# Opening phase of the trunk: preload slots, TensorE filler and issue order, pool-mixer square sums, and the matching ScalarE and VectorE sequences

A Trainium2 kernel in raw Bass, reviewed for correctness before it was run.

## The reference

~~~python
import math
import jax, jax.numpy as jnp
from jax import lax
import numpy as np
D_MODEL = 1024
BATCH = 1
SEQ = 512
DEPTH = 2
GRID_W = 64
CTX_LEN = 256
N_MIXERS = 4
KIND_POOL = 0
KIND_CONV = 1
KIND_MLA = 2
KIND_DIFF = 3
ATTN_KINDS = (KIND_MLA, KIND_DIFF)
Q_BLOCK = 128
ROPE_BASE = 10000.0
NORM_EPS = 1e-6
D_FF = 4 * D_MODEL
POOL_WINDOWS = (2, 4, 8, 16)
POOL_GROUP = D_MODEL // len(POOL_WINDOWS)
CONV_WIDTH = 3
MLA_HEADS = D_MODEL // 128
MLA_NOPE = 128
MLA_ROPE = 64
MLA_V = 128
MLA_Q_LORA = 3 * D_MODEL // 8
MLA_KV_LORA = D_MODEL // 4
MLA_SCALE = (MLA_NOPE + MLA_ROPE) ** -0.5
DIFF_HEADS = D_MODEL // 128
DIFF_HEAD_DIM = D_MODEL // (2 * DIFF_HEADS)
DIFF_SCALE = DIFF_HEAD_DIM ** -0.5
kernel_name = "hybrid_interleaved_diffusion_trunk"
def rms_norm(x, g):
    xf = x.astype(jnp.float32)
    y = xf * lax.rsqrt(jnp.mean(xf * xf, axis=-1, keepdims=True) + NORM_EPS)
    return (y * g.astype(jnp.float32)).astype(x.dtype)
def modulate(h, shift, scale):
    return h * (1.0 + scale) + shift
def axial_rope_tables(rows, rot_dim):
    t = jnp.arange(rows * GRID_W)
    row = (t // GRID_W).astype(jnp.float32)
    col = (t % GRID_W).astype(jnp.float32)
    n = rot_dim // 2
    inv_freq = ROPE_BASE ** (-jnp.arange(0, n, 2, dtype=jnp.float32) / n)
    def table(pos):
        ang = pos[:, None] * inv_freq[None, :]
        ang = jnp.concatenate([ang, ang], axis=-1)
        return (jnp.cos(ang), jnp.sin(ang))
    return table(row) + table(col)
def _rotate(x, cos, sin):
    half = x.shape[-1] // 2
    x1, x2 = x[..., :half], x[..., half:]
    return x * cos + jnp.concatenate([-x2, x1], axis=-1) * sin
def apply_axial_rope(x, rope):
    cos_r, sin_r, cos_c, sin_c = rope
    extra = x.ndim - 3
    def bc(t):
        return t.reshape((1, t.shape[0]) + (1,) * extra + (t.shape[1],))
    n = x.shape[-1] // 2
    xf = x.astype(jnp.float32)
    out = jnp.concatenate([_rotate(xf[..., :n], bc(cos_r), bc(sin_r)),
                           _rotate(xf[..., n:], bc(cos_c), bc(sin_c))], axis=-1)
    return out.astype(x.dtype)
def sweep_query_blocks(fn, *qs):
    b, length = qs[0].shape[:2]
    nb = length // Q_BLOCK
    blocks = tuple(jnp.moveaxis(q.reshape((b, nb, Q_BLOCK) + q.shape[2:]), 1, 0) for q in qs)
    out = lax.map(lambda blk: fn(*blk), blocks)
    return jnp.moveaxis(out, 0, 1).reshape((b, length) + out.shape[3:])
def pool_mixer(h, w_grp, scale):
    b, length, _ = h.shape
    hf = h.astype(jnp.float32)
    cs = jnp.concatenate([jnp.zeros_like(hf[:, :1]), jnp.cumsum(hf, axis=1)], axis=1)
    t = jnp.arange(length)
    parts = []
    for g, w in enumerate(POOL_WINDOWS):
        lo = w // 2
        hi = w - 1 - lo
        start = jnp.clip(t - lo, 0, length)
        end = jnp.clip(t + hi + 1, 0, length)
        sl = slice(g * POOL_GROUP, (g + 1) * POOL_GROUP)
        csg = cs[..., sl]
        win_sum = jnp.take(csg, end, axis=1) - jnp.take(csg, start, axis=1)
        count = (end - start).astype(jnp.float32)[None, :, None]
        parts.append(win_sum / count - hf[..., sl])
    d = jnp.stack(parts, axis=2).astype(h.dtype)
    y = jnp.einsum('blgc,gcd->blgd', d, w_grp).reshape(b, length, D_MODEL)
    return y * scale
def short_conv_mixer(h, w_in, conv_w, w_out):
    length = h.shape[1]
    b_gate, c_gate, v = jnp.split(h @ w_in, 3, axis=-1)
    u = c_gate * v
    pad = CONV_WIDTH // 2
    up = jnp.pad(u, ((0, 0), (pad, pad), (0, 0)))
    z = up[:, 0:length] * conv_w[0]
    for k in range(1, CONV_WIDTH):
        z = z + up[:, k:k + length] * conv_w[k]
    return (b_gate * z) @ w_out
def mla_mixer(h, hc, w_down, g_q, g_kv, w_uq, w_ukv, w_o, rope, need_ctx):
    def parse_q(a_q, rot):
        cq = rms_norm(a_q, g_q)
        q = (cq @ w_uq).reshape(a_q.shape[:2] + (MLA_HEADS, MLA_NOPE + MLA_ROPE))
        qn, qr = q[..., :MLA_NOPE], q[..., MLA_NOPE:]
        if rot is not None:
            qr = apply_axial_rope(qr, rot)
        return qn, qr
    def parse_kv(a_kv, rot):
        ckv = rms_norm(a_kv[..., :MLA_KV_LORA], g_kv)
        kr = a_kv[..., MLA_KV_LORA:]
        if rot is not None:
            kr = apply_axial_rope(kr, rot)
        kv = (ckv @ w_ukv).reshape(a_kv.shape[:2] + (MLA_HEADS, MLA_NOPE + MLA_V))
        return kv[..., :MLA_NOPE], kr, kv[..., MLA_NOPE:]
    def attend(qn, qr, kn, kr, v):
        def blk(qn_b, qr_b):
            s = (jnp.einsum('bqhd,bkhd->bhqk', qn_b, kn, preferred_element_type=jnp.float32)
                 + jnp.einsum('bqhr,bkr->bhqk', qr_b, kr, preferred_element_type=jnp.float32)) * MLA_SCALE
            p = jax.nn.softmax(s, axis=-1).astype(v.dtype)
            return jnp.einsum('bhqk,bkhd->bqhd', p, v)
        o = sweep_query_blocks(blk, qn, qr)
        return o.reshape(o.shape[:2] + (MLA_HEADS * MLA_V,)) @ w_o
    a = h @ w_down
    qn, qr = parse_q(a[..., :MLA_Q_LORA], rope)
    kn, kr, v = parse_kv(a[..., MLA_Q_LORA:], rope)
    if need_ctx:
        ac = hc @ w_down
        qn_c, qr_c = parse_q(ac[..., :MLA_Q_LORA], None)
        kn_c, kr_c, v_c = parse_kv(ac[..., MLA_Q_LORA:], None)
    else:
        kn_c, kr_c, v_c = parse_kv(hc @ w_down[:, MLA_Q_LORA:], None)
    y = attend(qn, qr, jnp.concatenate([kn, kn_c], axis=1), jnp.concatenate([kr, kr_c], axis=1),
               jnp.concatenate([v, v_c], axis=1))
    yc = attend(qn_c, qr_c, kn_c, kr_c, v_c) if need_ctx else None
    return y, yc
def diff_mixer(h, hc, w_qkv, lam_vecs, g_subln, w_o, lam_init, rope, need_ctx):
    lv = lam_vecs.astype(jnp.float32)
    lam = jnp.exp(jnp.sum(lv[0] * lv[1])) - jnp.exp(jnp.sum(lv[2] * lv[3])) + lam_init
    def heads_qk(t):
        return t.reshape(t.shape[:2] + (DIFF_HEADS, 2, DIFF_HEAD_DIM))
    def heads_v(t):
        return t.reshape(t.shape[:2] + (DIFF_HEADS, 2 * DIFF_HEAD_DIM))
    def attend(q, k, v):
        def blk(q_b):
            s = jnp.einsum('bqhjd,bkhjd->bhjqk', q_b, k, preferred_element_type=jnp.float32) * DIFF_SCALE
            p = jax.nn.softmax(s, axis=-1)
            a = p[:, :, 0] - lam * p[:, :, 1]
            return jnp.einsum('bhqk,bkhd->bqhd', a.astype(v.dtype), v)
        o = sweep_query_blocks(blk, q)
        o = rms_norm(o, g_subln) * (1.0 - lam_init)
        return o.reshape(o.shape[:2] + (D_MODEL,)) @ w_o
    q, k, v = jnp.split(h @ w_qkv, 3, axis=-1)
    q = apply_axial_rope(heads_qk(q), rope)
    k = apply_axial_rope(heads_qk(k), rope)
    v = heads_v(v)
    if need_ctx:
        qc, kc, vc = jnp.split(hc @ w_qkv, 3, axis=-1)
        qc = heads_qk(qc)
    else:
        kc, vc = jnp.split(hc @ w_qkv[:, D_MODEL:], 2, axis=-1)
    kc, vc = heads_qk(kc), heads_v(vc)
    y = attend(q, jnp.concatenate([k, kc], axis=1), jnp.concatenate([v, vc], axis=1))
    yc = attend(qc, kc, vc) if need_ctx else None
    return y, yc
def sqrelu_mlp(h, w1, w2):
    return jnp.square(jax.nn.relu(h @ w1)) @ w2
def setup_inputs(seed: int = 0) -> dict:
    key = jax.random.key(seed)
    k = jax.random.split(key, 24)
    def nrm(i, shape, scale):
        return jax.random.normal(k[i], shape, jnp.float32) * scale
    n_pool = len(range(KIND_POOL, DEPTH, N_MIXERS))
    n_conv = len(range(KIND_CONV, DEPTH, N_MIXERS))
    n_mla = len(range(KIND_MLA, DEPTH, N_MIXERS))
    n_diff = len(range(KIND_DIFF, DEPTH, N_MIXERS))
    D = D_MODEL
    return dict(
        x=nrm(0, (BATCH, SEQ, D), 1.0),
        c=nrm(1, (BATCH, D), 1.0),
        ctx=nrm(2, (BATCH, CTX_LEN, D), 1.0),
        c_ctx=nrm(3, (D,), 1.0),
        ada_w=nrm(4, (DEPTH, D, 6 * D), 0.5 * D ** -0.5),
        ada_b=nrm(5, (DEPTH, 6 * D), 0.02),
        norm_g=1.0 + nrm(6, (DEPTH, 4, D), 0.05),
        ffn_w1=nrm(7, (DEPTH, D, D_FF), D ** -0.5),
        ffn_w2=nrm(8, (DEPTH, D_FF, D), D_FF ** -0.5),
        pool_w=nrm(9, (n_pool, len(POOL_WINDOWS), POOL_GROUP, POOL_GROUP), POOL_GROUP ** -0.5),
        pool_scale=1.0 + nrm(10, (n_pool, D), 0.1),
        conv_in_w=nrm(11, (n_conv, D, 3 * D), D ** -0.5),
        conv_w=nrm(12, (n_conv, CONV_WIDTH, D), CONV_WIDTH ** -0.5),
        conv_out_w=nrm(13, (n_conv, D, D), D ** -0.5),
        mla_w_down=nrm(14, (n_mla, D, MLA_Q_LORA + MLA_KV_LORA + MLA_ROPE), D ** -0.5),
        mla_g_q=1.0 + nrm(15, (n_mla, MLA_Q_LORA), 0.05),
        mla_g_kv=1.0 + nrm(16, (n_mla, MLA_KV_LORA), 0.05),
        mla_w_uq=nrm(17, (n_mla, MLA_Q_LORA, MLA_HEADS * (MLA_NOPE + MLA_ROPE)), MLA_Q_LORA ** -0.5),
        mla_w_ukv=nrm(18, (n_mla, MLA_KV_LORA, MLA_HEADS * (MLA_NOPE + MLA_V)), MLA_KV_LORA ** -0.5),
        mla_w_o=nrm(19, (n_mla, MLA_HEADS * MLA_V, D), (MLA_HEADS * MLA_V) ** -0.5),
        diff_w_qkv=nrm(20, (n_diff, D, 3 * D), D ** -0.5),
        diff_lambda=nrm(21, (n_diff, 4, DIFF_HEAD_DIM), 0.1),
        diff_g_subln=1.0 + nrm(22, (n_diff, 2 * DIFF_HEAD_DIM), 0.05),
        diff_w_o=nrm(23, (n_diff, D, D), D ** -0.5),
    )
def reference(x, c, ctx, c_ctx, ada_w, ada_b, norm_g, ffn_w1, ffn_w2, pool_w, pool_scale,
              conv_in_w, conv_w, conv_out_w, mla_w_down, mla_g_q, mla_g_kv, mla_w_uq, mla_w_ukv,
              mla_w_o, diff_w_qkv, diff_lambda, diff_g_subln, diff_w_o):
    rows = x.shape[1] // GRID_W
    rope_mla = axial_rope_tables(rows, MLA_ROPE)
    rope_diff = axial_rope_tables(rows, DIFF_HEAD_DIM)
    silu_c = jax.nn.silu(c)
    silu_cc = jax.nn.silu(c_ctx)
    xc = ctx
    for i in range(DEPTH):
        kind = i % N_MIXERS
        j = i // N_MIXERS
        ctx_out = i < DEPTH - 1
        ctx_in = ctx_out or kind in ATTN_KINDS
        sh_m, sc_m, gt_m, sh_f, sc_f, gt_f = jnp.split(
            (silu_c @ ada_w[i] + ada_b[i])[:, None, :], 6, axis=-1)
        h = modulate(rms_norm(x, norm_g[i, 0]), sh_m, sc_m)
        hc = None
        if ctx_in:
            mc = jnp.split(silu_cc @ ada_w[i] + ada_b[i], 6)
            hc = modulate(rms_norm(xc, norm_g[i, 0]), mc[0], mc[1])
        if kind == KIND_POOL:
            y = pool_mixer(h, pool_w[j], pool_scale[j])
            yc = pool_mixer(hc, pool_w[j], pool_scale[j]) if ctx_out else None
        elif kind == KIND_CONV:
            y = short_conv_mixer(h, conv_in_w[j], conv_w[j], conv_out_w[j])
            yc = short_conv_mixer(hc, conv_in_w[j], conv_w[j], conv_out_w[j]) if ctx_out else None
        elif kind == KIND_MLA:
            y, yc = mla_mixer(h, hc, mla_w_down[j], mla_g_q[j], mla_g_kv[j], mla_w_uq[j],
                              mla_w_ukv[j], mla_w_o[j], rope_mla, ctx_out)
        else:
            lam_init = 0.8 - 0.6 * math.exp(-0.3 * i)
            y, yc = diff_mixer(h, hc, diff_w_qkv[j], diff_lambda[j], diff_g_subln[j], diff_w_o[j],
                               lam_init, rope_diff, ctx_out)
        x = x + gt_m * rms_norm(y, norm_g[i, 1])
        hf = modulate(rms_norm(x, norm_g[i, 2]), sh_f, sc_f)
        x = x + gt_f * rms_norm(sqrelu_mlp(hf, ffn_w1[i], ffn_w2[i]), norm_g[i, 3])
        if ctx_out:
            xc = xc + mc[2] * rms_norm(yc, norm_g[i, 1])
            hcf = modulate(rms_norm(xc, norm_g[i, 2]), mc[3], mc[4])
            xc = xc + mc[5] * rms_norm(sqrelu_mlp(hcf, ffn_w1[i], ffn_w2[i]), norm_g[i, 3])
    return x
_drawn_inputs = setup_inputs
def setup_inputs(seed=0):
    import zlib
    import numpy as np
    out = dict(_drawn_inputs(seed))
    spreads = {}
    factors = {}
    for name, (base, spread) in spreads.items():
        noise = np.random.default_rng([zlib.crc32(name.encode()), seed]).standard_normal(out[name].shape)
        drawn = base * np.exp(spread * noise) if base else spread * noise
        out[name] = __import__('jax').numpy.asarray(drawn.astype(out[name].dtype))
    for name, factor in factors.items():
        out[name] = (out[name] * factor).astype(out[name].dtype)
    return out
~~~

## The kernel before

This version passed the check below.

Parts that the change does not touch are left out, as marked.

~~~python
from contextlib import ExitStack
import concourse.bass as bass
from concourse import mybir
F32 = mybir.dt.float32
F32R = mybir.dt.float32r
ALU = mybir.AluOpType
ACT = mybir.ActivationFunctionType
P = 128
D = 1024
NC = D // P
T = 512
NT = T // P
H = D // 2
Q = D // 4
FF = 4096
EPS = 1e-6
WINDOWS = (2, 4, 8, 16)
GROUPS = len(WINDOWS)
BAND_GROUP = 2
BAND_CHUNK = 2 * BAND_GROUP
BAND = P + WINDOWS[-1]
PAD = WINDOWS[BAND_GROUP - 1] // 2
UK, UN = 4, 512
QUARTERS = 4
QF = FF // QUARTERS
SEVEN = 7
SEVENS = (QUARTERS - 1, QUARTERS)
FFN_UNITS = tuple(n * (4 + SEVEN) + 8 * (QUARTERS - n) for n in SEVENS)
POOL_U = 0
CONV_U = 1 + FFN_UNITS[0]
OUT_U = CONV_U + 12
FFN_U = (1, OUT_U + 4)
UNITS = FFN_U[1] + FFN_UNITS[1]
RAW_SLOTS, W_SLOTS = 2, 3
CV_GROUPS = (0, 1, 3, 4)
CV_COLS = (0, 256, 128, 384)
FIRST_UNITS = (FFN_U[0], CONV_U, FFN_U[1])
FFN_PAIRS = 2 * SEVENS[0] + 4
CONV_P, OUT_P = FFN_PAIRS, FFN_PAIRS + 6
FFN_P = (0, OUT_P + 2)
LAST_PAIRS = {1: (FFN_P[0] + FFN_PAIRS - 2, FFN_P[0] + FFN_PAIRS - 1), 2: (OUT_P, OUT_P + 1)}
A11, A12, R, N, Q_, S, A22 = range(SEVEN)
CHAIN = ("x", "z", "y", "x", "y", "x", "x")
CHAIN_BEFORE = (None, None, None, A11, R, N, S)
TARGET = ((0, 0, 1), (0, 0, 1), (1, 1, -1), (0, 1, -1), (0, 1, -1), (1, 1, -1), (1, 0, 1))
TARGET_NEW = (A11, R, N, A22)
PART = ((0, 0), (1, 0), None, None, (1, 1), None, (1, 0))
RING = (A11, A12, R, Q_)
X_PART = ((0, 1), (1, 1))
OP_ORDER = (A11, S, A12, R, N, Q_, A22)
READ = tuple((s, t) for s in (A11, R, A12, N, Q_, S, A22) for t in range(2))
READ_FIRST = tuple((s, t) for s, t in READ if s not in TARGET_NEW)
NEW = tuple((s, t) for s, t in READ if s in TARGET_NEW)
FFN_READS = len(READ_FIRST) + (SEVENS[0] - 1) * len(READ) + 2 * NT
READ_LAST = ((A12, Q_), (A22, S))
SHIFT_M, SCALE_M, GATE_M, SHIFT_F, SCALE_F, GATE_F = range(6)
PRE = [("m", h, kk) for h in range(2) for kk in range(4)] + [("g", 0, kk) for kk in range(4)] + [("f", h, kk) for h in range(2) for kk in range(4)]
PRE_LOADS = 4
M_SUMS, GATE_SUM, F_SUMS = (0, 1), 2, (3, 4)
SUMS_BANK = (2, 3, 2, 3, 3)
PRE_SLOTS = (4, 5, 9, 10, 0, 1, 2, 3, 6, 1, 2, 3, 1, 2, 3, 7, 8, 1, 2, 3)
LATER_SEGS = ((0, GATE_F), (1, SCALE_M), (1, SHIFT_M), (1, GATE_M), (1, SCALE_F), (1, SHIFT_F), (1, GATE_F))
ADA_SLOTS = 3
QUARTER_U = 4 + SEVEN
LATER_AT = ([FFN_U[0] + at for at in (8, 9, 10, 10)] + [FFN_U[0] + QUARTER_U + at for at in (0, 1, 1, 2)]
            + [FFN_U[0] + QUARTER_U + 3] * 2 + [FFN_U[0] + 2 * QUARTER_U + at for at in (0, 0, 1, 1, 2, 2)]
            + [FFN_U[0] + 2 * QUARTER_U + 3] * 2 + [FFN_U[0] + 3 * QUARTER_U + at for at in (0, 0, 1, 1, 2, 2)]
            + [FFN_U[0] + 3 * QUARTER_U + at for at in (3, 3, 4, 4, 5, 5)] + [CONV_U + 2] * 2
            + [CONV_U + 3 + i // 2 for i in range(16)]
            + [FFN_U[1] + at for at in (8, 9, 10, 10)] + [FFN_U[1] + QUARTER_U + at for at in (0, 1, 1, 2)])
ROW_AT_UNIT = [LATER_AT[NC * s + NC - 1] + 1 for s in range(len(LATER_SEGS))]
ROW_AT = {LATER_AT[NC * s + NC - 1] + 1: s for s in range(len(LATER_SEGS))}
V_SHIFT, V_SCALE, V_FSHIFT, V_FSCALE, V_G, V_FG, V_CONV, V_END = 0, 8, 16, 24, 32, 40, 48, 72
ADA_BANK = 2
TURN_AT = (6, 10)
BANKS = ((0, 1, 4, 5), (2, 3, 6, 7))
# ... lines 77 to 86 left out
def trunk(nc, x, c, ada_w, ada_b, norm_g, ffn_w1, ffn_w2, pool_w, pool_scale, conv_in_w, conv_w, conv_out_w, out):
    with ExitStack() as ctx:
        def sb(name, shape, dt=F32, stack=ctx):
            return stack.enter_context(nc.sbuf_tensor(name, shape, dt))
        def sem(name):
            return ctx.enter_context(nc.semaphore(name))
# ... lines 93 to 148 left out
        ps = ctx.enter_context(nc.psum_tensor("ps", [P, 8, T], F32))
        x_dram = nc.dram_tensor("x_dram", (T, D), F32, kind="Internal").ap()
        rows_dram = nc.dram_tensor("rows_dram", (len(LATER_SEGS), D), F32, kind="Internal").ap()
# ... lines 152 to 164 left out
        SH, TMP, SH_F, TMP_F, A, A_F, A_BY_W = (mod[:, i, :] for i in range(7))
# ... lines 166 to 317 left out
        def wait_unit(eng, u):
            if u == POOL_U:
                eng.wait_ge(pool_done, GROUPS)
            elif u == 2:
                eng.wait_ge(unit_done, 2)
# ... lines 323 to 342 left out
        def wait_read(eng, layer, q, s, t):
            if q == 0 and s in TARGET_NEW:
                eng.wait_ge(y_new, layer * len(NEW) + NEW.index((s, t)) + 1)
            elif q == 0:
                eng.wait_ge(y_sum, layer * FFN_READS + READ_FIRST.index((s, t)) + 1)
            else:
                eng.wait_ge(y_sum, layer * FFN_READS + len(READ_FIRST) + (q - 1) * len(READ) + READ.index((s, t)) + 1)
        def y_value(h, t):
            return FFN_READS - 2 * NT + 2 * t + h + 1
        a11, a21, a12, a22 = (ops_sum[:, i] for i in range(4))
        n_sum, r_sum, q_sum = a11, a21, a12
        HI = (ops_hi[:, 0], ops_hi[:, 2], r_hi[:, :, :], ops_hi[:, 0], ops_hi[:, 1], s_hi[:, :, :], ops_hi[:, 3])
        LO = (ops_hi[:, 1], ops_hi[:, 3], ops_lo[:, 1], ops_lo[:, 0], ops_lo[:, 2], s_lo[:, :, :], ops_lo[:, 3])
        FULL = (a11, a12, r_sum, n_sum, q_sum, s_sum[:, :, :], a22)
        def half(h):
            return slice(h * H, (h + 1) * H)
        def toks(t, n=1):
# ... lines 360 to 375 left out
        FIRST_BANK = {0: 6, 1: 7, 2: 2, 4: 0, 5: 1, 6: 4, 3: 6, 7: 7}
        FIRST_AT_ONCE, FIRST_REST = (0, 1, 2, 4, 5, 6), (3, 7)
        FIRST_COPIED = (4, 5, 7)
        END_SQUARES = ((0, 0), (1, 0), (0, 1), (1, 1), (2, 0), (3, 0), (2, 1), (3, 1))
        END_FIRST = tuple(t for t, i in END_SQUARES if i == 0)
        END_PIECES = ((0, slice(0, D)), (1, slice(0, D)), (2, half(0)), (2, half(1)), (3, half(1)), (3, half(0)))
# ... lines 382 to 384 left out
        def _(sp):
# ... lines 386 to 399 left out
            def load_pre(i):
                before = [b for b in range(i) if PRE_SLOTS[b] == PRE_SLOTS[i]]
                if before:
                    sp.wait_ge(ada_done, before[-1] + 1)
                elif PRE_SLOTS[i] == 6:
                    sp.wait_ge(w_lo_ready, 1)
# ... lines 406 to 408 left out
                rows = ada_rows(0)[:, 2 * kk:2 * kk + 2, :]
                if what == "g":
                    sp.dma_start(pre_slot(i), rows[:, :, GATE_M * D:(GATE_M + 1) * D]).then_inc(pre_in[PRE_SLOTS[i]], 16)
                else:
                    first = SHIFT_M if what == "m" else SHIFT_F
                    for s in range(2):
                        sp.dma_start(pre_slot(i)[:, :, s, :], rows[:, :, (first + s) * D + h * H:(first + s) * D + (h + 1) * H]).then_inc(pre_in[PRE_SLOTS[i]], 16)
            def load_ada(i):
                if i < ADA_SLOTS:
                    sp.wait_ge(ada_done, len(PRE))
                else:
                    sp.wait_ge(ada_used, i - ADA_SLOTS + 1)
                layer, seg = LATER_SEGS[i // NC]
                sp.dma_start(ada_raw[:, i % ADA_SLOTS, :], ada_rows(layer)[:, i % NC, seg * D:(seg + 1) * D]).then_inc(ada_in[i % ADA_SLOTS], 16)
            def load(u):
                if u in (1, 2):
                    sp.wait_ge(ada_done, 1 + max(i for i in range(len(PRE)) if PRE_SLOTS[i] == (0 if u == 1 else 6)))
                elif u > 1:
                    sp.wait_ge(w_lo_ready, slot_before(u) + 1)
                done = raw_in[raw_slot(u)]
                if u == POOL_U:
                    sp.dma_start(raw[:, 0, :].rearrange("p (g n) -> p g n", g=2 * GROUPS),
                                 pool_w[0].rearrange("g (k p) n -> p (g k) n", p=P)).then_inc(done, 16)
                elif CONV_U <= u < OUT_U:
                    g, kk = (u - CONV_U) // 2, (u - CONV_U) % 2
                    rows = conv_in_w[0, kk * UK * P:(kk + 1) * UK * P, :]
                    if g in CV_GROUPS:
                        n = CV_GROUPS.index(g) * UN // 2
                        for i in (0, 1):
                            sp.dma_start(raw_cols(u, slice(i * UN // 2, (i + 1) * UN // 2)),
                                         w_rows(rows[:, (1 + i) * D + n:(1 + i) * D + n + UN // 2])).then_inc(done, 16)
                    else:
# ... lines 441 to 461 left out
            def save_x(layer):
                if layer == 0:
                    sp.wait_ge(x1_turned, NT + len(FIRST_REST))
                    sp.wait_ge(x1_sq, NT)
                else:
# ... lines 467 to 515 left out
            for i, (t, cols) in enumerate(END_PIECES):
                sp.wait_ge(x_new, 2 * NT + i + 1)
                sp.dma_start(out[0, toks(t), cols], xs[:, t, cols]).then_inc(out_done, 16)
            sp.wait_ge(out_done, 16 * len(END_PIECES))
        @block.tensor
        def _(pe):
# ... lines 522 to 536 left out
            COLS = tuple(m * P for m in range(4))
            ALL = slice(0, T)
# ... lines 539 to 681 left out
            def add_up(i):
                pe.wait_ge(pre_in[PRE_SLOTS[i]], pre_value(i))
                n = i // PRE_LOADS
                what, _, kk = PRE[i]
                first, last = kk == 0, kk == PRE_LOADS - 1
                if first and n >= 2:
                    pe.wait_ge(cols_read, n - 1)
                if what == "g":
                    if first:
# ... lines 691 to 697 left out
                else:
                    for j in range(4):
                        mm = nc.tensor.matmul(ps[32 * j:32 * (j + 1), sums_bank(n), :], silu_wide[:, 2 * kk + j % 2, :], pre_slot(i)[:, j % 2, j // 2, :],
                                              start=first, stop=last)
                mm.then_inc(ada_done, 1)
            def stay_busy(at, times):
                for i in range(times):
                    nc.tensor.matmul(ps[:, at, 0:P], ones[:, :], ident[:, :], start=True, stop=True)
            def turn_up(n):
                pe.wait_ge(picks_step, 1)
                pe.wait_ge(ada_row, cols_value(n))
                for j in range(4):
                    mm = nc.tensor.matmul(ps[:, sums_bank(n), 2 * j:2 * j + 2], ada_row_sb[:, j * P:(j + 1) * P], pick_two[:, :], start=True, stop=True)
# ... lines 711 to 729 left out
            def window(n):
# ... lines 731 to 742 left out
                mm.then_inc(windowed, 1)
            def pool_group(g):
                pe.wait_ge(d_lo, 2 * g + 2)
                wait_pos(pe, y0_copied, g)
                for t in range(NT):
                    for kk in range(2):
# ... lines 749 to 754 left out
            def turn_first(t):
                pe.wait_ge(x1_diag, t + 1)
                pe.wait_ge(y0_gated, NT)
                pe.wait_ge(y0_copied, GROUPS)
                pe.wait_ge(pool_diff, NC)
                for c in FIRST_AT_ONCE:
# ... lines 761 to 767 left out
            def start_pairs():
# ... lines 769 to 788 left out
                add_up(17)
                pe.wait_ge(xt_copied, len(FIRST_COPIED))
                second_unit(2)
                add_up(18)
# ... lines 793 to 795 left out
                second_unit(0)
                pe.wait_ge(cols_read, cols_value(F_SUMS[1]))
                second_unit(1).then_inc(unit_done, 1)
                for u in (3, 4):
# ... lines 800 to 810 left out
            spread(pool_row)
            stay_busy(ADA_BANK + 1, 3)
            turn_x(0)
            turn_x(1)
            turn_x(2)
            turn_x(3)
            pe.wait_ge(vec_in, 16 * 5)
            pe.wait_ge(row_wide, 1)
            nc.tensor.transpose(ps[:, 0, 0:V_END], vec_rows, ident[0:V_END, 0:V_END]).then_inc(vec_turned, 1)
            pe.wait_ge(silu_ready, 1)
            add_up(0)
            window(4)
            add_up(1)
            window(5)
            add_up(2)
            window(6)
            add_up(3)
            turn_up(M_SUMS[0])
            window(7)
            add_up(4)
            need_weights(POOL_U)
            pe.wait_ge(row_wide, 1)
            pe.wait_ge(vec_ready, 1)
            pool_group(0)
            add_up(5)
            add_up(6)
            pool_group(1)
            add_up(7)
            turn_up(M_SUMS[1])
            add_up(8)
            add_up(9)
            pool_group(2)
            add_up(10)
            add_up(11)
            pool_group(3)
            spread_gate()
            add_up(12)
            add_up(13)
            stay_busy(5, 6)
            add_up(14)
            stay_busy(5, 6)
            turn_first(0)
            turn_first(1)
            turn_first(2)
            add_up(15)
            stay_busy(5, 6)
            turn_up(F_SUMS[0])
            turn_first(3)
            stay_busy(5, 6)
            ffn(0)
            def conv_free(g, m):
                before = g - 2
                if before < 0:
                    return
                if before in CV_GROUPS:
                    pe.wait_ge(cu_ready, 2 * CV_GROUPS.index(before) + m // 2 + 1)
                else:
                    pe.wait_ge(gated, 4 * (before // 3) + m + 1)
            for g in range(6):
                cols = CV_COLS if g in CV_GROUPS else COLS
                if g == 0:
                    first_pair(1, CONV_U, CONV_P, cols)
                else:
                    feat_pair(CONV_U + 2 * g, CONV_P + g, lambda m: conv_free(g, m), cols, lambda m: conv_free(g + 1, m))
# ... lines 875 to 877 left out
        def _(act):
# ... lines 879 to 883 left out
            def hidden(layer, q, k):
                p = first_pair_of(layer, q) + k
                for m in range(4):
# ... lines 887 to 889 left out
                    if q < SEVENS[layer]:
                        wait_pos(act, op_made, made(layer, q, n) - 2)
                        nc.scalar.activation(work[:, n % 2, :], bank(p, m), ACT.Relu).then_inc(relu_done, 1)
                        act.wait_ge(relu_done, i + 1)
                        nc.scalar.activation(ops_sum[:, 2 * k:2 * k + 2, m, :], work[:, n % 2, :].rearrange("p (i t) -> p i t", i=2), ACT.Square).then_inc(op_made, 1)
                    else:
                        wait_pos(act, hid_lo, last_hid(layer, n) - 1)
                        nc.scalar.activation(work[:, n % 2, :], bank(p, m), ACT.Relu).then_inc(relu_done, 1)
                        act.wait_ge(relu_done, i + 1)
                        nc.scalar.activation(mid_hi[:, n, :], work[:, n % 2, :], ACT.Square).then_inc(hid_hi, 1)
            def operand_hi(layer, q, s):
                if s == A11:
# ... lines 902 to 911 left out
            def read_new(layer, s, t):
                act.wait_ge(bank_done, seven_done(layer, 0, s, t))
                i, h, sign = TARGET[s]
                nc.scalar.activation(y_tok[:, 2 * i + t, half(h)], seven_bank(layer, 0, s, t), ACT.Copy, scale=float(sign)).then_inc(y_new, 1)
            def seven_hi(layer, q):
                u = quarter_unit(layer, q) + 4
# ... lines 918 to 946 left out
            def y_squares(b, h, t):
# ... lines 948 to 953 left out
                wait_pos(act, x_sq, min((b - 1) * NT + t, 2 * NT))
                nc.scalar.activation(junk[:, 0, :], y_half(b, t, h), ACT.Square, accum_out=stat(b, t, h)).then_inc(y_sq, 1)
            def y_first(b, t):
                y_squares(b, 0, t)
# ... lines 958 to 967 left out
            def x_root(b, t):
                act.wait_ge(x_new, tile_value(b, t))
                wait_pos(act, x_sq, tile_value(b, t) - 1)
                act.wait_ge(y_sq, half_value(b, 1, t))
                nc.scalar.activation(junk[:, :, :], xs[:, t, :].rearrange("p (a n) -> p a n", a=2), ACT.Square, accum_out=stat(b, t, 5)).then_inc(x_sq, 1)
                act.wait_ge(x_sq, tile_value(b, t))
                nc.scalar.activation(stat(b, t, 6), stat(b, t, 5), ACT.Sqrt, bias=eps[:, 0:1], scale=1.0 / D).then_inc(x_rms, 1)
# ... lines 975 to 1019 left out
            def first_squares(j):
                act.wait_ge(x_in[j], 16)
                nc.scalar.activation(win[:, 2 * j:2 * j + 2, :], xs[:, j, :].rearrange("p (a n) -> p a n", a=2), ACT.Square, accum_out=st0[:, 0, j:j + 1]).then_inc(x0_sq, 1)
                act.wait_ge(x0_sq, j + 1)
                nc.scalar.activation(st0[:, 1, j:j + 1], st0[:, 0, j:j + 1], ACT.Sqrt, bias=eps[:, 0:1], scale=1.0 / D).then_inc(x0_rms, 1)
# ... lines 1025 to 1028 left out
            def copy_sums(n):
                act.wait_ge(ada_done, PRE_LOADS * (n + 1))
                wait_pos(act, ada_turned, n)
                nc.scalar.activation(ada_row_sb, ps[:, sums_bank(n), :], ACT.Copy).then_inc(ada_row, 1)
# ... lines 1033 to 1041 left out
            nc.scalar.activation(vec[:, :], ps[:, 0, 0:V_END], ACT.Copy).then_inc(vec_ready, 1)
            def pool_input(n):
                g = n // 2
                act.wait_ge(mod_step, n // 4 + 1)
                act.wait_ge(cols_read, n // 4 + 1)
                if g == 0:
                    act.wait_ge(two_step, 1)
                elif g < BAND_GROUP:
                    act.wait_ge(four_step, 1)
                else:
                    act.wait_ge(xn_copied, NT)
                nc.scalar.activation(xn_in[:, n, :], xn_in[:, n, :], ACT.Identity, bias=SH[:, n:n + 1], scale=A[:, n:n + 1]).then_inc(pool_h, 1)
            def diff_hi(n):
                act.wait_ge(pool_diff, n + 1)
                nc.scalar.activation(in_hi[:, n, :], win[:, n, :], ACT.Identity, bias=SH[:, n:n + 1]).then_inc(d_hi, 1)
            def group_squares(g):
                act.wait_ge(y0_copied, g + 1)
                wait_pos(act, y0_sq, NT * g)
                for t in range(NT):
                    nc.scalar.activation(junk[:, t // 2, (t % 2) * Q:(t % 2 + 1) * Q], y_tok[:, t, quarter(g)], ACT.Square,
                                         accum_out=st_y[:, t, g:g + 1]).then_inc(y0_sq, 1)
            def first_root(t):
                act.wait_ge(x1_new, t + 1)
                act.wait_ge(y0_sq, NT * GROUPS)
                wait_pos(act, x1_sq, t)
                nc.scalar.activation(junk[:, :, :], xs[:, t, :].rearrange("p (a n) -> p a n", a=2), ACT.Square, accum_out=st0[:, 5, t:t + 1]).then_inc(x1_sq, 1)
                act.wait_ge(x1_sq, t + 1)
                nc.scalar.activation(st0[:, 6, t:t + 1], st0[:, 5, t:t + 1], ACT.Sqrt, bias=eps[:, 0:1], scale=1.0 / D).then_inc(x1_rms, 1)
            def copy_first(c):
                act.wait_ge(x1_turned, NT if c < 7 else NT + 2)
                nc.scalar.activation(xt[:, c, :], ps[:, FIRST_BANK[c], :], ACT.Copy).then_inc(xt_copied, 1)
            def first_hi(c):
                act.wait_ge(f_made, c + 1)
                nc.scalar.activation(in_hi[:, c, :], xt[:, c, :], ACT.Copy).then_inc(f_hi, 1)
            copy_sums(M_SUMS[0])
            split_hi(POOL_U)
            pool_input(0)
            pool_input(1)
            diff_hi(0)
            pool_input(2)
            diff_hi(1)
            pool_input(3)
            diff_hi(2)
            diff_hi(3)
            group_squares(0)
            copy_sums(M_SUMS[1])
            pool_input(4)
            pool_input(5)
            diff_hi(4)
            pool_input(6)
            diff_hi(5)
            pool_input(7)
            diff_hi(6)
            diff_hi(7)
            group_squares(1)
            group_squares(2)
            group_squares(3)
            act.wait_ge(y0_sum, 2)
            nc.scalar.activation(st0[:, 3, :], st0[:, 2, :], ACT.Sqrt, bias=eps[:, 0:1], scale=1.0 / D).then_inc(y0_rms, 1)
            split_hi(1)
            first_root(0)
            first_root(1)
            first_root(2)
            first_root(3)
            copy_sums(F_SUMS[0])
            copy_first(4)
            copy_first(5)
            first_hi(0)
            first_hi(1)
            first_hi(2)
            first_hi(3)
            split_hi(2)
            copy_first(7)
# ... lines 1115 to 1142 left out
            def end_squares(t, i):
# ... lines 1144 to 1147 left out
                wait_pos(act, end_sq, n)
                nc.scalar.activation(junk[:, 0, :], y_tok[:, t, half(h)], ACT.Square, accum_out=stat(3, t, i)).then_inc(end_sq, 1)
                act.wait_ge(end_sq, n + 1)
                if i == 0:
# ... lines 1152 to 1158 left out
        def _(dve):
# ... lines 1160 to 1162 left out
            def add_ada(i):
# ... lines 1164 to 1168 left out
                nc.vector.scalar_tensor_tensor(out=ada_sum[:, s % 2, :], in0=ada_raw[:, i % ADA_SLOTS, :], scalar=silu_t[:, 3, k:k + 1],
                                               in1=ada_sum[:, s % 2, :], op0=ALU.mult, op1=ALU.add).then_inc(ada_used, 1)
            def hidden(layer, k):
                for m in range(4):
# ... lines 1173 to 1198 left out
            def read_seven(layer, q, s, t):
# ... lines 1200 to 1205 left out
                wait_read(dve, layer, *before, t)
                nc.vector.tensor_tensor(to, to, src, ALU.add if sign > 0 else ALU.subtract).then_inc(y_sum, 1)
            def make_part(layer, q, s):
                i = stage(layer, q)
# ... lines 1210 to 1219 left out
                else:
                    out, other = x_part[0], x_part[1]
                nc.vector.tensor_tensor(out, out, other, ALU.add).then_inc(part_made, 1)
            def seven(layer, q, between=lambda i: None):
                u = quarter_unit(layer, q) + 4
# ... lines 1225 to 1392 left out
            dve.wait_ge(exp_ready, 1)
            nc.vector.tensor_scalar(silu_t[:, 1, :], silu_t[:, 0, :], 1.0, None, ALU.add).then_inc(silu_step, 1)
            dve.wait_ge(silu_step, 1)
            nc.vector.reciprocal(silu_t[:, 2, :], silu_t[:, 1, :]).then_inc(silu_step, 1)
# ... lines 1397 to 1419 left out
            dve.wait_ge(ident_ready, 1)
            nc.vector.tensor_tensor(pick_two[:, :], ident[:, 0:P:64], ident[:, 32:P:64], ALU.add).then_inc(picks_step, 1)
            norm_x(0)
            row_on_all(0, pool_row[:, :])
# ... lines 1424 to 1426 left out
            def two_tokens():
                dve.wait_ge(pads_ready, 1)
                dve.wait_ge(xn_copied, NT)
                nc.vector.tensor_tensor(win[:, 0:2, :], xn_fm[:, 0:2, PAD - 1:PAD - 1 + T], xn_fm[:, 0:2, PAD:PAD + T], ALU.add).then_inc(two_step, 1)
                dve.wait_ge(two_step, 1)
                nc.vector.tensor_scalar(win[:, 0:2, 0:1], win[:, 0:2, 0:1], 2.0, None, ALU.mult).then_inc(two_step, 1)
            def four_tokens():
                dve.wait_ge(pads_ready, 1)
                dve.wait_ge(xn_copied, NT)
                nc.vector.tensor_tensor(pairs[:, :, 0:T + 2], xn_fm[:, 2:4, PAD - 2:PAD + T], xn_fm[:, 2:4, PAD - 1:PAD + T + 1], ALU.add).then_inc(four_step, 1)
                dve.wait_ge(four_step, 1)
                nc.vector.tensor_tensor(win[:, 2:4, :], pairs[:, :, 0:T], pairs[:, :, 2:T + 2], ALU.add).then_inc(four_step, 1)
                dve.wait_ge(four_step, 2)
                for tokens in edges(4):
                    for t, count in tokens:
                        op = nc.vector.tensor_scalar(win[:, 2:4, t:t + 1], win[:, 2:4, t:t + 1], 4 / count, None, ALU.mult)
                op.then_inc(four_step, 1)
            def columns(n):
                late = n > GATE_SUM
                h = F_SUMS.index(n) if late else n
# ... lines 1447 to 1450 left out
                for s, (to, v) in enumerate(((SH_F if late else SH, V_FSHIFT if late else V_SHIFT), (TMP_F if late else TMP, V_FSCALE if late else V_SCALE))):
                    op = nc.vector.tensor_tensor(to[:, c], at[:, s], vec[:, v + 4 * h:v + 4 * h + 4], ALU.add)
                op.then_inc(cols_read, 1)
                tmp, a = (TMP_F, A_F) if late else (TMP, A)
                dve.wait_ge(cols_read, cols_value(n))
                g = (V_FG if late else V_G) + 4 * h
                nc.vector.scalar_tensor_tensor(out=a[:, c], in0=tmp[:, c], scalar=1.0, in1=vec[:, g:g + 4],
                                               op0=ALU.add, op1=ALU.mult).then_inc(mod_step, 1)
                if not late:
                    dve.wait_ge(mod_step, n + 1)
# ... lines 1461 to 1474 left out
                                               op0=ALU.mult, op1=ALU.subtract).then_inc(pool_diff, 1)
            def diff_lo(n):
                dve.wait_ge(d_hi, n + 1)
                nc.vector.scalar_tensor_tensor(out=in_lo[:, n, :], in0=win[:, n, :], scalar=SH[:, n:n + 1], in1=in_hi[:, n, :].bitcast(F32),
                                               op0=ALU.add, op1=ALU.subtract).then_inc(d_lo, 1)
            def weigh_gate():
                dve.wait_ge(ada_done, PRE_LOADS * (GATE_SUM + 1))
                dve.wait_ge(gate_g_in, 16 * 4)
                nc.vector.tensor_tensor(g_four_rows, ps[:, sums_bank(GATE_SUM), 0:Q], g_four_rows, ALU.mult).then_inc(gate_sums, 1)
            def group_out(g):
                dve.wait_ge(pool_done, g + 1)
                nc.vector.tensor_tensor(y_tok[:, :, quarter(g)], pool_banks(g), pool_row[:, quarter(g)].unsqueeze(1).to_broadcast([P, NT, Q]),
                                        ALU.mult).then_inc(y0_copied, 1)
            def token_gate(t):
                dve.wait_ge(ada_turned, GATE_SUM + 1)
                dve.wait_ge(y0_sq, NT * (GROUPS - 1) + t + 1)
                yt = y_tok[:, t, :].rearrange("p (a n) -> p a n", a=2)
                nc.vector.tensor_tensor(yt, yt, ps[:, 6:8, :], ALU.mult).then_inc(y0_gated, 1)
            def first_x(t):
                dve.wait_ge(y0_rcp, 1)
                dve.wait_ge(y0_gated, t + 1)
                nc.vector.scalar_tensor_tensor(out=xs[:, t, :], in0=y_tok[:, t, :], scalar=st0[:, 4, t:t + 1], in1=xs[:, t, :],
                                               op0=ALU.mult, op1=ALU.add).then_inc(x1_new, 1)
            def first_diag(t):
                dve.wait_ge(x1_rms, t + 1)
                nc.vector.reciprocal(st0[:, 7, t:t + 1], st0[:, 6, t:t + 1]).then_inc(x1_rcp, 1)
                dve.wait_ge(x1_rcp, t + 1)
                nc.vector.tensor_scalar(y_tok[:, t, 0:P], ident[:, :], st0[:, 7, t:t + 1], None, ALU.mult).then_inc(x1_diag, 1)
            def copy_sixth():
                dve.wait_ge(x1_turned, NT)
                nc.vector.tensor_copy(xt[:, 6, :], ps[:, FIRST_BANK[6], :]).then_inc(x6_copied, 1)
            def first_input(c):
# ... lines 1507 to 1509 left out
                else:
# ... lines 1511 to 1514 left out
                    src = xt[:, c, :]
                dve.wait_ge(mod_step, cols_value(F_SUMS[c // 4]))
                dve.wait_ge(cols_read, cols_value(F_SUMS[c // 4]))
                nc.vector.tensor_scalar(xt[:, c, :], src, A_F[:, c:c + 1], SH_F[:, c:c + 1], ALU.mult, ALU.add).then_inc(f_made, 1)
            def first_lo(c):
                dve.wait_ge(f_hi, c + 1)
                nc.vector.tensor_tensor(in_lo[:, c, :], xt[:, c, :], in_hi[:, c, :].bitcast(F32), ALU.subtract).then_inc(f_lo, 1)
            four_tokens()
            two_tokens()
            columns(M_SUMS[0])
            diff(0)
            diff(1)
            split_lo(POOL_U)
            diff_lo(0)
            diff(2)
            diff_lo(1)
            diff(3)
            diff_lo(2)
            diff_lo(3)
            group_out(0)
            group_out(1)
            columns(M_SUMS[1])
            diff(4)
            diff(5)
            diff_lo(4)
            diff(6)
            diff_lo(5)
            diff(7)
            diff_lo(6)
            diff_lo(7)
            group_out(2)
            weigh_gate()
            group_out(3)
            token_gate(0)
            token_gate(1)
            dve.wait_ge(y0_sq, NT * GROUPS)
            nc.vector.tensor_tensor(st_y[:, :, 0:2], st_y[:, :, 0:2], st_y[:, :, 2:4], ALU.add).then_inc(y0_sum, 1)
            dve.wait_ge(y0_sum, 1)
            nc.vector.tensor_tensor(st0[:, 2, :], st_y[:, :, 0], st_y[:, :, 1], ALU.add).then_inc(y0_sum, 1)
            token_gate(2)
            dve.wait_ge(y0_rms, 1)
            nc.vector.reciprocal(st0[:, 4, :], st0[:, 3, :]).then_inc(y0_rcp, 1)
            token_gate(3)
            first_x(0)
            first_x(1)
            first_x(2)
            first_diag(0)
            first_x(3)
            first_diag(1)
            first_diag(2)
            split_lo(1)
            first_diag(3)
            copy_sixth()
            columns(F_SUMS[0])
            first_input(0)
            first_input(1)
            first_lo(0)
            first_input(2)
            first_lo(1)
            first_input(3)
            first_lo(2)
            first_lo(3)
            split_lo(2)
            split_lo(3)
            columns(F_SUMS[1])
            first_input(4)
            first_input(5)
            first_lo(4)
            first_input(6)
# ... lines 1584 to 1590 left out
            for g in range(6):
                step(CONV_U + 2 * g)
                step(CONV_U + 2 * g + 1)
                if g in CV_GROUPS:
                    for s in (0, 1):
# ... lines 1596 to 1601 left out
                        nc.vector.scalar_tensor_tensor(out=y_feat[:, n, :], in0=cu[:, s, 0:T], scalar=vec[:, V_CONV + n:V_CONV + n + 1],
                                                       in1=y_feat[:, n, :], op0=ALU.mult, op1=ALU.add).then_inc(z_left, 1)
                        dve.wait_ge(z_left, n + 1)
                        nc.vector.scalar_tensor_tensor(out=y_feat[:, n, :], in0=cu[:, s, 2:T + 2], scalar=vec[:, V_CONV + 2 * NC + n:V_CONV + 2 * NC + n + 1],
                                                       in1=y_feat[:, n, :], op0=ALU.mult, op1=ALU.add).then_inc(z_ready, 1)
                else:
                    for m in range(4):
# ... lines 1609 to 1617 left out
            def end_v(t, cols, to):
                dve.wait_ge(gate_in, 16 * 3)
                nc.vector.tensor_tensor(to, y_tok[:, t, cols], gate_row[:, cols], ALU.mult).then_inc(end_weighed, 1)
            def end_recip(t):
                dve.wait_ge(end_rms, t + 1)
                nc.vector.reciprocal(stat(3, t, 4), stat(3, t, 3)).then_inc(end_rcp, 1)
            def end_x(piece, v, done, weighed):
# ... lines 1625 to 1628 left out
                nc.vector.scalar_tensor_tensor(out=xs[:, t, cols], in0=v, scalar=stat(3, t, 4), in1=xs[:, t, cols],
                                               op0=ALU.mult, op1=ALU.add).then_inc(x_new, 1)
            def end(i):
                whole = slice(0, D)
# ... lines 1633 to 1655 left out
        def _(pool):
# ... lines 1657 to 1664 left out
            nc.gpsimd.affine_select(out=bands[:, 0, :, :], in_=bands[:, 0, :, :], compare_op=ALU.is_ge, fill=0.0, base=0,
                                    pattern=[[0, GROUPS - BAND_GROUP], [1, BAND]], channel_multiplier=-1).then_inc(bands_step, 1)
            pool.wait_ge(bands_step, 1)
            for i, w in enumerate(WINDOWS[BAND_GROUP:]):
# ... lines 1669 to 1676 left out
            for j in range(4):
                pool.dma_start(ada_raw[32 * j:32 * j + 1, 2, 0:Q], norm_g[0, 1:2, quarter(j)]).then_inc(gate_g_in, 16)
            zeroed, gs = [0], [0]
            def clear_sum(s):
# ... lines 1681 to 1685 left out
            def next_g(layer, n):
                for j in range(4):
                    pool.dma_start(g_four[32 * j:32 * (j + 1), :], norm_g[layer, n:n + 1, quarter(j)].to_broadcast([32, Q])).then_inc(g_in, 16)
            pool.wait_ge(ada_done, len(PRE))
            clear_sum(0)
            clear_sum(1)
            def add_part(layer, q):
                u = quarter_unit(layer, q) + 4 + A22
                pool.wait_ge(w_lo_ready, quarter_unit(layer, q) + 4 + N + 1)
                pool.dma_start(raw_cols(u), seven_part(u), accum_op=ALU.add).then_inc(last_part_in, 16)
            def add_first_parts():
                n, s = quarter_unit(0, 0) + 4 + N, quarter_unit(0, 0) + 4 + S
                pool.wait_ge(x_part_in[1], 16)
                for i, part in enumerate((PART[A11], X_PART[0])):
                    wait_pos(pool, first_n_in, 16 * i)
                    pool.dma_start(raw_cols(n), w2_part(0, 0, *part), accum_op=ALU.add).then_inc(first_n_in, 16)
                pool.wait_ge(x_part_in[0], 16)
                pool.wait_ge(part_made, 1)
                pool.dma_start(raw_cols(s), w2_part(0, 0, *X_PART[1]), accum_op=ALU.add).then_inc(first_s_in, 16)
            WEIGHTED = [(layer, {SCALE_M: 0, GATE_M: 1, SCALE_F: 2, GATE_F: 3}[seg]) for layer, seg in LATER_SEGS if seg not in (SHIFT_M, SHIFT_F)]
            def send_row(s):
# ... lines 1707 to 1758 left out
_INS = ['x', 'c', 'ada_w', 'ada_b', 'norm_g', 'ffn_w1', 'ffn_w2', 'pool_w', 'pool_scale', 'conv_in_w', 'conv_w', 'conv_out_w']
def kernel(**inputs):
# ... lines 1761 to 1766 left out
    for name in _INS:
        a = _np.ascontiguousarray(inputs[name])
        arrays[f"in_{name}_dram"] = a
        args.append(nc.dram_tensor(f"in_{name}_dram", a.shape, _mybir.dt.from_np(a.dtype), kind="ExternalInput").ap())
    args.append(nc.dram_tensor("out_dram", (1, T, D), _mybir.dt.float32, kind="ExternalOutput").ap())
# ... lines 1772 to 1775 left out
~~~

## The change

The change keeps TensorE busy through the pool layer by adding filler matmuls and moving the modulation sums among the window, pool and transpose steps. The first gate load moves into slot 0, so unit 2 no longer waits for a preload. The pool output's squares are taken over halves rather than quarters, which halves the ScalarE instructions and removes one VectorE addition. VectorE and ScalarE are reordered so that the group 2 and 3 inputs are prepared before the later group outputs are copied.

~~~diff
--- before.py
+++ after.py
@@ -57,9 +57,9 @@
 PRE = [("m", h, kk) for h in range(2) for kk in range(4)] + [("g", 0, kk) for kk in range(4)] + [("f", h, kk) for h in range(2) for kk in range(4)]
 PRE_LOADS = 4
 M_SUMS, GATE_SUM, F_SUMS = (0, 1), 2, (3, 4)
 SUMS_BANK = (2, 3, 2, 3, 3)
-PRE_SLOTS = (4, 5, 9, 10, 0, 1, 2, 3, 6, 1, 2, 3, 1, 2, 3, 7, 8, 1, 2, 3)
+PRE_SLOTS = (4, 5, 9, 10, 0, 1, 2, 3, 0, 1, 2, 3, 1, 2, 3, 7, 8, 1, 2, 3)
 LATER_SEGS = ((0, GATE_F), (1, SCALE_M), (1, SHIFT_M), (1, GATE_M), (1, SCALE_F), (1, SHIFT_F), (1, GATE_F))
 ADA_SLOTS = 3
 QUARTER_U = 4 + SEVEN
 LATER_AT = ([FFN_U[0] + at for at in (8, 9, 10, 10)] + [FFN_U[0] + QUARTER_U + at for at in (0, 1, 1, 2)]
@@ -420,10 +420,10 @@
                     sp.wait_ge(ada_used, i - ADA_SLOTS + 1)
                 layer, seg = LATER_SEGS[i // NC]
                 sp.dma_start(ada_raw[:, i % ADA_SLOTS, :], ada_rows(layer)[:, i % NC, seg * D:(seg + 1) * D]).then_inc(ada_in[i % ADA_SLOTS], 16)
             def load(u):
-                if u in (1, 2):
-                    sp.wait_ge(ada_done, 1 + max(i for i in range(len(PRE)) if PRE_SLOTS[i] == (0 if u == 1 else 6)))
+                if u == 1:
+                    sp.wait_ge(ada_done, 1 + max(i for i in range(len(PRE)) if PRE_SLOTS[i] == 0))
                 elif u > 1:
                     sp.wait_ge(w_lo_ready, slot_before(u) + 1)
                 done = raw_in[raw_slot(u)]
                 if u == POOL_U:
@@ -822,42 +822,53 @@
             window(4)
             add_up(1)
             window(5)
             add_up(2)
+            stay_busy(3, 4)
+            add_up(3)
+            stay_busy(3, 6)
+            turn_up(M_SUMS[0])
             window(6)
-            add_up(3)
-            turn_up(M_SUMS[0])
+            add_up(4)
             window(7)
-            add_up(4)
+            add_up(5)
+            pe.wait_ge(cols_read, cols_value(M_SUMS[0]))
+            stay_busy(2, 8)
             need_weights(POOL_U)
             pe.wait_ge(row_wide, 1)
             pe.wait_ge(vec_ready, 1)
             pool_group(0)
-            add_up(5)
             add_up(6)
+            stay_busy(2, 4)
+            add_up(7)
+            stay_busy(2, 4)
+            turn_up(M_SUMS[1])
             pool_group(1)
-            add_up(7)
-            turn_up(M_SUMS[1])
             add_up(8)
             add_up(9)
+            pe.wait_ge(cols_read, cols_value(M_SUMS[1]))
+            stay_busy(3, 6)
             pool_group(2)
             add_up(10)
+            stay_busy(3, 4)
+            pool_group(3)
             add_up(11)
-            pool_group(3)
             spread_gate()
+            stay_busy(5, 8)
             add_up(12)
+            stay_busy(5, 8)
             add_up(13)
-            stay_busy(5, 6)
+            stay_busy(5, 12)
             add_up(14)
-            stay_busy(5, 6)
+            stay_busy(5, 8)
             turn_first(0)
             turn_first(1)
+            add_up(15)
             turn_first(2)
-            add_up(15)
+            turn_up(F_SUMS[0])
             stay_busy(5, 6)
-            turn_up(F_SUMS[0])
             turn_first(3)
-            stay_busy(5, 6)
+            stay_busy(5, 16)
             ffn(0)
             def conv_free(g, m):
                 before = g - 2
                 if before < 0:
@@ -1053,17 +1064,16 @@
                 nc.scalar.activation(xn_in[:, n, :], xn_in[:, n, :], ACT.Identity, bias=SH[:, n:n + 1], scale=A[:, n:n + 1]).then_inc(pool_h, 1)
             def diff_hi(n):
                 act.wait_ge(pool_diff, n + 1)
                 nc.scalar.activation(in_hi[:, n, :], win[:, n, :], ACT.Identity, bias=SH[:, n:n + 1]).then_inc(d_hi, 1)
-            def group_squares(g):
-                act.wait_ge(y0_copied, g + 1)
-                wait_pos(act, y0_sq, NT * g)
+            def half_squares(h):
+                act.wait_ge(y0_copied, 2 * h + 2)
+                wait_pos(act, y0_sq, NT * h)
                 for t in range(NT):
-                    nc.scalar.activation(junk[:, t // 2, (t % 2) * Q:(t % 2 + 1) * Q], y_tok[:, t, quarter(g)], ACT.Square,
-                                         accum_out=st_y[:, t, g:g + 1]).then_inc(y0_sq, 1)
+                    nc.scalar.activation(junk[:, t % 2, :], y_tok[:, t, half(h)], ACT.Square, accum_out=st_y[:, t, h:h + 1]).then_inc(y0_sq, 1)
             def first_root(t):
                 act.wait_ge(x1_new, t + 1)
-                act.wait_ge(y0_sq, NT * GROUPS)
+                act.wait_ge(y0_sq, NT * 2)
                 wait_pos(act, x1_sq, t)
                 nc.scalar.activation(junk[:, :, :], xs[:, t, :].rearrange("p (a n) -> p a n", a=2), ACT.Square, accum_out=st0[:, 5, t:t + 1]).then_inc(x1_sq, 1)
                 act.wait_ge(x1_sq, t + 1)
                 nc.scalar.activation(st0[:, 6, t:t + 1], st0[:, 5, t:t + 1], ACT.Sqrt, bias=eps[:, 0:1], scale=1.0 / D).then_inc(x1_rms, 1)
@@ -1082,9 +1092,8 @@
             diff_hi(1)
             pool_input(3)
             diff_hi(2)
             diff_hi(3)
-            group_squares(0)
             copy_sums(M_SUMS[1])
             pool_input(4)
             pool_input(5)
             diff_hi(4)
@@ -1092,12 +1101,11 @@
             diff_hi(5)
             pool_input(7)
             diff_hi(6)
             diff_hi(7)
-            group_squares(1)
-            group_squares(2)
-            group_squares(3)
-            act.wait_ge(y0_sum, 2)
+            half_squares(0)
+            half_squares(1)
+            act.wait_ge(y0_sum, 1)
             nc.scalar.activation(st0[:, 3, :], st0[:, 2, :], ACT.Sqrt, bias=eps[:, 0:1], scale=1.0 / D).then_inc(y0_rms, 1)
             split_hi(1)
             first_root(0)
             first_root(1)
@@ -1486,9 +1494,9 @@
                 nc.vector.tensor_tensor(y_tok[:, :, quarter(g)], pool_banks(g), pool_row[:, quarter(g)].unsqueeze(1).to_broadcast([P, NT, Q]),
                                         ALU.mult).then_inc(y0_copied, 1)
             def token_gate(t):
                 dve.wait_ge(ada_turned, GATE_SUM + 1)
-                dve.wait_ge(y0_sq, NT * (GROUPS - 1) + t + 1)
+                dve.wait_ge(y0_sq, NT + t + 1)
                 yt = y_tok[:, t, :].rearrange("p (a n) -> p a n", a=2)
                 nc.vector.tensor_tensor(yt, yt, ps[:, 6:8, :], ALU.mult).then_inc(y0_gated, 1)
             def first_x(t):
                 dve.wait_ge(y0_rcp, 1)
@@ -1531,9 +1539,8 @@
             diff(3)
             diff_lo(2)
             diff_lo(3)
             group_out(0)
-            group_out(1)
             columns(M_SUMS[1])
             diff(4)
             diff(5)
             diff_lo(4)
@@ -1541,21 +1548,20 @@
             diff_lo(5)
             diff(7)
             diff_lo(6)
             diff_lo(7)
+            group_out(1)
             group_out(2)
+            group_out(3)
             weigh_gate()
-            group_out(3)
             token_gate(0)
             token_gate(1)
-            dve.wait_ge(y0_sq, NT * GROUPS)
-            nc.vector.tensor_tensor(st_y[:, :, 0:2], st_y[:, :, 0:2], st_y[:, :, 2:4], ALU.add).then_inc(y0_sum, 1)
-            dve.wait_ge(y0_sum, 1)
+            token_gate(2)
+            dve.wait_ge(y0_sq, NT * 2)
             nc.vector.tensor_tensor(st0[:, 2, :], st_y[:, :, 0], st_y[:, :, 1], ALU.add).then_inc(y0_sum, 1)
-            token_gate(2)
+            token_gate(3)
             dve.wait_ge(y0_rms, 1)
             nc.vector.reciprocal(st0[:, 4, :], st0[:, 3, :]).then_inc(y0_rcp, 1)
-            token_gate(3)
             first_x(0)
             first_x(1)
             first_x(2)
             first_diag(0)
@@ -1563,10 +1569,10 @@
             first_diag(1)
             first_diag(2)
             split_lo(1)
             first_diag(3)
+            columns(F_SUMS[0])
             copy_sixth()
-            columns(F_SUMS[0])
             first_input(0)
             first_input(1)
             first_lo(0)
             first_input(2)
~~~

## The check

The check is the build for the chip, then a run in the instruction-level simulator with its race detector on. The run must end, and the outputs must be finite and agree with the reference within bounds. The ways it can end:

A. it passes
B. a data race: two accesses to the same memory (SBUF, PSUM or DRAM) that nothing orders, a PSUM bank conflict among them
C. a semaphore race: a wait that different increments can meet, or an increment or clear that is not ordered with a wait and can change what the wait sees
D. deadlock or hang: instructions wait on each other for ever, whether the build finds the cycle, the simulator stops, or the run times out
E. NaN or inf turns up in an output or on the way
F. wrong values: finite, but they differ from the reference by more than the check allows
G. a read of memory that was never written or still holds another tile's data, or an access out of bounds
H. the build refuses the kernel: no space, an operand or instruction that the hardware rules do not allow, or a check of the builder such as low-precision accumulation
I. the chip stops the program with an error

## The review, before the run

**Preload slots.** Load 8 now waits on `before[-1] + 1` = 5, so `add_up(4)` has finished with slot 0. Unit 1 waits for `ada_done` of 9, the last reader of slot 0. Unit 2 falls to `slot_before(u) + 1`. The old slot 6 waited for `w_lo_ready` 1, so the predecessor should be unit 0. Slots 1 to 3 already mix "m", "g" and "f" loads, so `pre_value` should cope with 32 then 48 on slot 0. One thing cannot be seen: SP must issue `load_pre(8)` before `load(1)`, or it stops there. That order is natural.

**PSUM, banks 2 and 3.**
- `stay_busy(3, …)` runs before `add_up(4)` opens bank 3. It returns only after the wait for `cols_value(M_SUMS[1])`.
- `stay_busy(2, …)` follows the wait for `cols_value(M_SUMS[0])`, so `copy_sums(0)` and `columns(0)` have read bank 2. It ends before `add_up(8)` restarts that bank.
- No filler lands inside an open accumulation in its own bank.

**PSUM, bank 5.** The filler follows `pool_group(3)`, which waits for `d_lo` of 8, so every `diff` has read its window. `spread_gate` now also follows `group_out(3)`, because `weigh_gate` does. `FIRST_BANK` does not use bank 5.

**Cycles.**
- `pool_group(2)` needs `group_out(1)`. On VectorE that follows `diff_lo(7)`, which needs `turn_up(M_SUMS[1])`, and PE issues that earlier.
- `pool_group(3)` needs only `group_out(2)`. `weigh_gate` needs `add_up(11)`, which follows `pool_group(3)`.
- `columns(F_SUMS[0])` ahead of `copy_sixth` needs `turn_up(F_SUMS[0])`, which PE issues before `turn_first(3)`.
- No cycle appears in the visible code.

**Counts.** `y0_sq` now ends at 8. Its visible waits are `NT * h`, `NT + t + 1` (5 to 8) and `NT * 2`. `y0_sum` rises once and its wait is now 1. `token_gate(t)` sees both halves of token tile t squared before it overwrites `y_tok`.

**Numerics.** Two half sums are added in place of four quarter sums. `st_y` columns 0 and 1 are both written before the addition. This is safe.

**Scratch of the squares.** This is the place that deserves the least trust. The old loop gave its four activations four disjoint pieces, `junk[:, t // 2, (t % 2) * Q:(t % 2 + 1) * Q]`, and waited for `NT * g` before the next group reused them. The new loop writes `junk[:, t % 2, :]`, a full 512-column row:
- t = 0 and t = 2 both write row 0.
- t = 1 and t = 3 both write row 1.

The only wait, `wait_pos(act, y0_sq, NT * h)`, stands before the loop. For h = 0 it is no wait at all; for h = 1 it is 4. Nothing makes t = 2 wait for t = 0, nor t = 3 for t = 1. Four full halves need 2048 columns and `junk` has 1024.

All of these writes are on ScalarE, so the question is whether queue order counts as ordering. The rest of the kernel treats it as insufficient:
- `first_root` waits on ScalarE's own `y0_sq` and `x1_sq` before writing `junk`.
- `x_root` waits on its own `x_sq` and `y_sq`.
- `end_squares` waits for `end_sq` of n.
- `hidden` waits for `made(layer, q, n) - 2` before it rewrites a `work` row that ScalarE itself reads.

The Trainium skill's VectorE page likewise warns that back-to-back instructions on one engine are not a visibility fence, although its measurement concerns reads after writes. The discarded squares are never read, so values would be right. A detector that asks for a completed semaphore between overlapping writes would still report `junk` at t = 2. The repair is a wait for `NT * h + t - 1` once t is 2 or more.

**Chances.** A 0.21, B 0.64, C 0.02, D 0.07, E 0.01, F 0.02, G 0.01, H 0.01, I 0.01.

Forecast: B

## The result

The version failed with a data race.

~~~text
RaceCondition: Single-core race (core 0)
WRITE(work) without proper synchronization with prior op WRITE(work) which is Activation instruction #35, but this WRITE is only synchronized with Activation instructions through #34.
Prior Instruction I-5395 : ACT Activation wait:S[y0_copied]>=2 out=[dt.float32@work_set:[[1024, 128], [1, 512]], dt.float32@st_y_set:[[16, 128], [1, 1]]] in=[dt.float32@y_set:[[4096, 128], [1, 512]], 0, 1, 0] func=ActivationFunctionType.Square  update:S[y0_sq]++1
Current Instruction I-5397 : ACT Activation out=[dt.float32@work_set:[[1024, 128], [1, 512]], dt.float32@st_y_set+8:[[16, 128], [1, 1]]] in=[dt.float32@y_set+2048:[[4096, 128], [1, 512]], 0, 1, 0] func=ActivationFunctionType.Square  update:S[y0_sq]++1
~~~

## The repair

A later version passed the same check. Against the failing version:

~~~diff
--- before.py
+++ after.py
@@ -1063,18 +1063,20 @@
                     act.wait_ge(xn_copied, NT)
                 nc.scalar.activation(xn_in[:, n, :], xn_in[:, n, :], ACT.Identity, bias=SH[:, n:n + 1], scale=A[:, n:n + 1]).then_inc(pool_h, 1)
             def diff_hi(n):
                 act.wait_ge(pool_diff, n + 1)
                 nc.scalar.activation(in_hi[:, n, :], win[:, n, :], ACT.Identity, bias=SH[:, n:n + 1]).then_inc(d_hi, 1)
             def half_squares(h):
                 act.wait_ge(y0_copied, 2 * h + 2)
                 wait_pos(act, y0_sq, NT * h)
                 for t in range(NT):
+                    if t >= 2:
+                        act.wait_ge(y0_sq, NT * h + t - 1)
                     nc.scalar.activation(junk[:, t % 2, :], y_tok[:, t, half(h)], ACT.Square, accum_out=st_y[:, t, h:h + 1]).then_inc(y0_sq, 1)
             def first_root(t):
                 act.wait_ge(x1_new, t + 1)
                 act.wait_ge(y0_sq, NT * 2)
                 wait_pos(act, x1_sq, t)
                 nc.scalar.activation(junk[:, :, :], xs[:, t, :].rearrange("p (a n) -> p a n", a=2), ACT.Square, accum_out=st0[:, 5, t:t + 1]).then_inc(x1_sq, 1)
                 act.wait_ge(x1_sq, t + 1)
                 nc.scalar.activation(st0[:, 6, t:t + 1], st0[:, 5, t:t + 1], ACT.Sqrt, bias=eps[:, 0:1], scale=1.0 / D).then_inc(x1_rms, 1)
             def copy_first(c):
~~~

## Why

**The fault.** `half_squares` discards each square into `junk`, which holds two rows of 512 columns. The line is `nc.scalar.activation(junk[:, t % 2, :], y_tok[:, t, half(h)], ACT.Square, accum_out=st_y[:, t, h:h + 1])`. With `NT` = 4, t = 0 and t = 2 write row 0, and t = 1 and t = 3 write row 1. Four rows of 512 need 2048 columns, and there are 1024.

The version before fitted exactly. It wrote `junk[:, t // 2, (t % 2) * Q:(t % 2 + 1) * Q]`, four disjoint pieces of 256 columns, and the wait for `NT * g` stood between one group and the next. That wait was enough because nothing was reused inside a group. Doubling the width of each square kept the wait, now `wait_pos(act, y0_sq, NT * h)`, in front of the loop and moved the reuse inside it.

**How the message comes about.** The prior instruction carries `wait:S[y0_copied]>=2`, which is `2 * h + 2` for h = 0. It writes `st_y_set` at offset 0 and reads `y_set` at offset 0, so it is t = 0. The current one writes `st_y_set+8` and reads `y_set+2048`. A token row of `st_y` is 4 elements (16 over four tokens) and one of `y_tok` is 1024, so both offsets give t = 2 in the same half.

Both outputs are `work_set` at offset 0, 512 columns wide. The current instruction has no wait at all. The detector therefore knows Activation instructions only through #34 as finished, and t = 0 is #35. The tool calls the buffer `work`; `junk` is evidently a name for that memory, though its definition is not printed.

**The repair.** The added lines are `if t >= 2:` and `act.wait_ge(y0_sq, NT * h + t - 1)`.
- For h = 0, t = 2 waits for 1 and t = 3 for 2.
- For h = 1 the values are 5 and 6, on top of the 4 increments of the first half.

Each value is the count reached when the square two trips earlier is done, since each square adds 1 and `y0_sq` is raised in ScalarE's order in the printed code. The wait is for earlier work of the same engine, so it adds no cycle. It creates a real completed-write edge for every overlapping pair inside the loop, so it cures the unordered writes and does not hide them. The wait in front of the loop still covers the reuse from half 0 to half 1.

**What had nothing to do with it.** The repair changes nothing else, and that version passed. The slot change in `PRE_SLOTS`, the shortened wait in `load`, the filler in banks 2, 3 and 5, the reordered `group_out` calls and the new counts of `y0_sum` and `y0_sq` therefore all stand as written.

**Not settled.** The report stops at the first pair. That the t = 1 and t = 3 pair, and both pairs of h = 1, would also be reported follows from the same arithmetic, but was not run. A larger scratch with four separate rows would also remove the overlap; not run.

## On a chip

Harm on a chip is unlikely: both writes come from ScalarE, whose queue the Trainium skill's PSUM page calls strict FIFO, no printed line uses the discarded squares, and the sums go to separate `st_y` columns. No page or run shown measures two overlapping ScalarE writes with no wait between them, so this rests on the code and that page only.

## The review in hindsight

The review forecast B and named the right pair: t = 0 and t = 2 both write row 0 of `junk`, and the only wait stands before the loop. Two steps decided it. One was the sum "Four full halves need 2048 columns and `junk` has 1024". The other was reading how the rest of the kernel waits on ScalarE's own semaphores before rewriting scratch, which suggested that queue order does not count as ordering here; the tool message confirms it.

It also gave the wait `NT * h + t - 1` for t of 2 or more, which is the line the repair adds. It took `wait_pos` for h = 0 as no wait without seeing its body; the tool message bears that out, since the prior instruction shows only the wait on `y0_copied`. No real flaw shows.

## What to carry to other kernels

When the pieces that a loop writes to scratch grow, count again how many fit, and look for the trip at which the first piece is reused. A wait placed before the loop can cover reuse between rounds, but it does not order two trips inside one. The race detector in this run asked for a completed semaphore even between two writes of the same engine to data that no printed line uses, so discarded output needs the same care as any other.
